# A change to a kernel

A Trainium2 kernel in Tile. Each change is traced through the code before it is run; then its result is given, and at the end why.

## The inputs

From the reference program:

~~~python
D_MODEL = 1024
BATCH = 1
SEQ = 1024
DEPTH = 1
RWKV_HEADS = 8
RWKV_HD = 64
RWKV_W = RWKV_HEADS * RWKV_HD
DECAY_LORA = 64
ICLR_LORA = 64
VRES_LORA = 32
GATE_LORA = 128
LNX_EPS = 64e-5
SB_HEADS = 8
SB_HD = 64
SB_W = SB_HEADS * SB_HD
SB_BLOCK = 128
MEM_LEN = 256
MEM_HEADS = 4
MEM_HD = 128
MEM_W = MEM_HEADS * MEM_HD
N_BRANCH = 3
BRANCH_W = 512
D_FF = 2816
CONV_W = 3
NORM_EPS = 1e-6
RWKV_SPLITS = (RWKV_W, RWKV_W, RWKV_W, DECAY_LORA, ICLR_LORA, GATE_LORA)
RWKV_COLS = sum(RWKV_SPLITS)
IN_COLS = RWKV_COLS + 3 * SB_W + MEM_W + N_BRANCH * D_MODEL
kernel_name = "hybrid_rwkv7_stickbreak_memxattn_convffn"
~~~

The reference program's inputs, by name, type and shape:

~~~text
x: float32 [1, 1024, 1024]
mem: float32 [1, 256, 1024]
norm1_g: float32 [1, 1024]
w_in: float32 [1, 1024, 6912]
shift_mu: float32 [1, 1792]
decay_w0: float32 [1, 512]
decay_w2: float32 [1, 64, 512]
iclr_a0: float32 [1, 512]
iclr_a2: float32 [1, 64, 512]
gate_g2: float32 [1, 128, 512]
k_k: float32 [1, 512]
k_a: float32 [1, 512]
r_k: float32 [1, 8, 64]
lnx_g: float32 [1, 512]
lnx_b: float32 [1, 512]
vres_v0: float32 [0, 512]
vres_v1: float32 [0, 512, 32]
vres_v2: float32 [0, 32, 512]
sb_q_norm_g: float32 [1, 64]
sb_k_norm_g: float32 [1, 64]
mem_norm_g: float32 [1, 1024]
w_mem_kv: float32 [1, 1024, 1024]
mem_q_norm_g: float32 [1, 128]
mem_k_norm_g: float32 [1, 128]
w_branch: float32 [1, 3, 512, 1024]
w_out: float32 [1, 1024, 1024]
norm2_g: float32 [1, 1024]
w_up: float32 [1, 1024, 5632]
conv_w: float32 [1, 3, 5632]
conv_b: float32 [1, 5632]
w_down: float32 [1, 2816, 1024]
~~~

## The kernel

This version passes the check below. Parts that the changes do not touch are left out, as marked.

~~~python
import itertools
import math
from contextlib import ExitStack
import numpy as np
import concourse.bass as bass
import concourse.tile as tile
from concourse import mybir
from concourse._compat import with_exitstack
F32 = mybir.dt.float32
F32R = mybir.dt.float32r
BF16 = mybir.dt.bfloat16
AF = mybir.ActivationFunctionType
ALU = mybir.AluOpType
AX = mybir.AxisListType
T = 1024
D = 1024
# ... lines 17 to 20 left out
NF = FF // 128
# ... lines 22 to 25 left out
PCOLS = {}
_n = 0
for _name, _w in (
    ("g1", 8), ("mu", 14), ("w0", 4), ("a0", 4), ("k_k", 4), ("k_a", 4), ("r_k", 4),
    ("lnx_g", 4), ("lnx_b", 4), ("sbq", 1), ("sbk", 1), ("memg", 8), ("memq", 1),
    ("memk", 1), ("g2", 8), ("cw0", 44), ("cw1", 44), ("cw2", 44), ("cb", 44),
# ... lines 32 to 35 left out
KON = {}
_n = 0
for _name, _w in (("ident", 128), ("blk", 128), ("ones", 128), ("mm", 128), ("ind", 2), ("sb", 128)):
    KON[_name] = (_n, _w)
    _n += _w
NKON = _n
class Trunk:
    def __init__(self, ctx, tc, I, out, dbg=None):
        self.ctx, self.tc, self.nc, self.I, self.out = ctx, tc, tc.nc, I, out
        self.dbg = dbg or {}
        self.uid = 0
    def nm(self, s):
# ... lines 48 to 54 stand in the diff
        return self.pool_s.tile(shape, dt, name=self.nm(tag), tag=tag, bufs=bufs)
    def par(self, name, i=0, n=1):
        o, _ = PCOLS[name]
        return self.params[:, o + i : o + i + n]
    def load_w(self, src):
        raw = self.pool_wt.tile([128, 1024], F32, name=self.nm("wr"), tag="wr", bufs=2)
        self.nc.sync.dma_start(raw, src)
        return raw
    def split_raw(self, raw, hi, lo):
        self.nc.scalar.activation(hi, raw, AF.Copy)
        self.nc.gpsimd.tensor_tensor(lo, raw, hi.bitcast(F32), ALU.subtract)
        return hi, lo
    def split_w(self, src):
        raw = self.load_w(src)
        hi = self.pool_wt.tile([128, 1024], F32R, name=self.nm("wh"), tag="wh", bufs=2)
        lo = self.pool_wt.tile([128, 1024], F32R, name=self.nm("wl"), tag="wl", bufs=2)
        return self.split_raw(raw, hi, lo)
    def mm3(self, outs, w, x, first, last):
        for pi, (a, b) in enumerate(((0, 0), (0, 1), (1, 0))):
            for h, o in enumerate(outs):
                self.nc.tensor.matmul(o, w[a], x[b][h], start=(first and pi == 0), stop=(last and pi == 2))
    def proj(self, src):
        w = self.split_w(src)
        out = [self.ps("mm"), self.ps("mm")]
        for k in range(8):
            ks = slice(k * 128, (k + 1) * 128)
            self.mm3(out, [a[:, ks] for a in w], self.xin(k), k == 0, k == 7)
        return out
    def transpose(self, out, in_):
        n = in_.shape[0]
        self.nc.tensor.transpose(out, in_, self.ident[:n, :n])
    def setup(self):
        nc, tc = self.nc, self.tc
        E = self.ctx.enter_context
        self.pool_c = E(tc.tile_pool(name="const", bufs=1))
        self.bufs_p = {"mm": 4, "g": 4}
        self.pool_ps = E(tc.tile_pool(name="psum", bufs=4, space=bass.MemoryType.PSUM))
        self.pool_d = E(tc.tile_pool(name="dram", bufs=1, space=bass.MemoryType.DRAM))
        self.pool_wt = E(tc.tile_pool(name="weights", bufs=2))
        self.pool_s = E(tc.tile_pool(name="small", bufs=2))
# ... lines 95 to 100 left out
        self.ident, self.blk, self.ones = kon("ident"), kon("blk"), kon("ones")
# ... lines 102 to 109 left out
        self.x2d = self.pool_d.tile([8, 128, 1024], F32, name="x2d")
        self.khd = self.pool_d.tile([128, 1024], F32, name="khd")
        self.vmd = self.pool_d.tile([128, 1024], F32, name="vmd")
        self.ggd = self.pool_d.tile([4, 2, 128, 1024], F32, name="ggd")
    def consts(self):
        nc = self.nc
        self.half = self.pool_c.tile([128, 16], F32, name="half")
        nc.vector.memset(self.half, -0.5)
# ... lines 118 to 121 left out
        nc.vector.tensor_scalar(self.omm, self.par("mu", 0, 14), -1.0, 1.0, ALU.mult, ALU.add)
        self.omka = self.pool_c.tile([128, 4], F32, name="omka")
        nc.vector.tensor_scalar(self.omka, self.par("k_a", 0, 4), -1.0, 1.0, ALU.mult, ALU.add)
# ... lines 125 to 128 left out
    def rsqrt(self, out, ss, n, scale, eps):
        nc = self.nc
        t = self.small("rs", [128, 16])
        nc.vector.tensor_scalar(t[:, :n], ss, scale, eps, ALU.mult, ALU.add)
        nc.gpsimd.tensor_tensor(out, t[:, :n], self.half[:, :n], ALU.pow)
    def startup(self):
        nc = self.nc
        self.xhi, self.xlo, sqs, ws = [], [], [], []
        first = (12, 13, 4)
        for k in range(8):
            if k < 6 and k % 2 == 0:
                raww = self.load_w(self.I["w_in"][first[k // 2]])
            raw = self.t4("at")
            nc.sync.dma_start(raw, self.I["xT"][k * 128 : (k + 1) * 128, :])
            hi = self.pool_x.tile([128, 1024], F32R, name=f"xhi{k}")
            lo = self.pool_x.tile([128, 1024], F32R, name=f"xlo{k}")
            nc.scalar.activation(hi, raw, AF.Copy, scale=self.par("g1", k))
            nc.vector.scalar_tensor_tensor(lo, raw, self.par("g1", k), hi.bitcast(F32), ALU.mult, ALU.subtract)
            self.xhi.append(hi)
            self.xlo.append(lo)
            if k < 6 and k % 2 == 0:
                if k < 4:
                    hi = self.pool_wt.tile([128, 1024], F32R, name=self.nm("wh"), tag="wh", bufs=2)
                    lo = self.pool_wt.tile([128, 1024], F32R, name=self.nm("wl"), tag="wl", bufs=2)
                else:
                    hi, lo = self.t4(dt=F32R), self.t4(dt=F32R)
# ... lines 155 to 160 stand in the diff
        nc.sync.dma_start(self.lora, self.I["lora"])
        self.seg = self.t4("A")
        nc.sync.dma_start(self.seg, self.I["seg"])
        self.xin = lambda k: [[t[k][:, h * 512 : (h + 1) * 512] for h in range(2)] for t in (self.xhi, self.xlo)]
        pps = [[self.ps(t), self.ps(t)] for t in ("mm", "mm", "g")]
        for k in range(8):
            ks = slice(k * 128, (k + 1) * 128)
            for w, pp in zip(ws, pps):
# ... lines 169 to 176 stand in the diff
        self.rsc2 = self.pool_c.tile([128, 8], F32, name="rsc2")
        nc.vector.tensor_tensor(self.rsc2, self.rsc, self.rsc, ALU.mult)
        self.rbc = self.pool_x.tile([128, 1024], F32, name="rbc")
        ex = self.t4("at")
        for j in range(8):
            nc.scalar.activation(ex[:, j * 128 : (j + 1) * 128], self.ones, AF.Copy, scale=self.rsc[:, j : j + 1])
        for h in range(2):
            pt = self.ps("g")
            for j in range(4):
                self.transpose(pt[:, j * 128 : (j + 1) * 128], ex[:, (h * 4 + j) * 128 : (h * 4 + j + 1) * 128])
            nc.scalar.activation(self.rbc[:, h * 512 : (h + 1) * 512], pt, AF.Copy)
        self.wa = self.shifted(12, "A", pps[0])
        nc.scalar.activation(self.wa[0:64], self.wa[0:64], AF.Tanh)
        self.sg = self.shifted(13, "A", pps[1])
        nc.scalar.activation(self.sg, self.sg, AF.Sigmoid)
        return self.shifted(4, "at", pps[2])
    def shifted(self, ti, tag, pp=None):
        nc = self.nc
        pp = pp or self.proj(self.I["w_in"][ti])
        pr = self.t4(n=1026)
        nc.vector.memset(pr[:, 0:1], 0.0)
        for h in range(2):
            nc.vector.tensor_tensor(pr[:, 1 + h * 512 : 1 + (h + 1) * 512], pp[h], self.rbc[:, h * 512 : (h + 1) * 512], ALU.mult)
        tmp = self.t4()
        nc.scalar.activation(tmp[:, :1024], pr[:, 0:1024], AF.Copy, scale=self.par("mu", ti))
        out = self.t4(tag, n=1024)
        nc.vector.scalar_tensor_tensor(out[:, :1024], pr[:, 1:1025], self.omm[:, ti : ti + 1], tmp[:, :1024], ALU.mult, ALU.add)
        return out
    def bcast_heads(self, f, tag="w4"):
# ... lines 206 to 212 left out
        for h in range(2):
            pt = self.ps("g")
            for j in range(4):
                self.transpose(pt[:, j * 128 : (j + 1) * 128], ex[:, (h * 4 + j) * 128 : (h * 4 + j + 1) * 128])
            out.append(pt)
        return out
    def head_ss(self, sq):
        nc = self.nc
        pst = self.ps("g")
# ... lines 222 to 235 left out
    def rwkv_prep(self, p, krv):
# ... lines 237 to 251 left out
        nc.scalar.activation(kp, a, AF.Identity, scale=self.par("k_a", p), bias=self.omka[:, p : p + 1])
# ... lines 253 to 260 left out
        pst = self.head_ss(P)
# ... lines 262 to 269 left out
        for h, hs in enumerate(halves):
            pt = self.ps("g")
# ... lines 272 to 282 left out
        nc.scalar.activation(g, g, AF.Copy, scale=self.par("lnx_g", p))
# ... lines 284 to 290 left out
        nc.scalar.activation(Q, cc, AF.Exp, scale=EXPM, bias=self.offs[:, 1:2])
        nc.vector.memset(P[:, 0:1], 0.0)
        bc = self.bcast_heads(inv, "qk")
        kk, b = k, a
# ... lines 295 to 298 left out
        for h, hs in enumerate(halves):
# ... lines 300 to 304 left out
            nc.vector.scalar_tensor_tensor(ra4[:, :, 1], self.c8(P[:, hs]), -1.0, self.c8(kk[:, hs]), ALU.mult, ALU.mult)
            nc.vector.tensor_scalar(ra4[:, :, 1, 0], self.c8(kk[:, hs])[:, :, 0], -math.exp(OFF), None, ALU.mult)
            self.spill(p, h, 0, ra)
            bp = self.t4("qk")
            nc.gpsimd.tensor_tensor(
                self.c8(bp), self.c8(bk), pc[:, h * 8 : h * 8 + 8].unsqueeze(2).to_broadcast([128, 8, 128]), ALU.mult)
            for f in range(2):
                mt = self.t4("qk")
                mt4 = mt.rearrange("p (c h t) -> p c h t", c=4, h=2)
                pm = [self.ps("g"), self.ps("g")]
                for c in range(4):
                    o = (f * 4 + c) * 128
                    for h2 in range(2):
                        q = slice(h2 * 64, h2 * 64 + 64)
                        nc.tensor.matmul(pm[h2][:, c * 128 : (c + 1) * 128], bk[q, o : o + 128], ra[q, o : o + 128], start=True, stop=True)
                for h2 in range(2):
                    nc.vector.tensor_tensor(
                        mt4[:, :, h2], pm[h2].rearrange("p (c t) -> p c t", c=4),
# ... lines 323 to 326 left out
                for h2 in range(2):
                    i0 = p * 32 + h2 * 16 + h * 8 + f * 4
                    nc.sync.dma_start(self.mad[i0 : i0 + 4].rearrange("c s t -> s c t"), mt4[0:64, :, h2, 64:128])
                yield
            bt = self.t4("qk")
            for f in range(2):
                pt = self.ps("g")
                for c in range(4):
                    self.transpose(pt[:, c * 128 : (c + 1) * 128], bp[:, (f * 4 + c) * 128 : (f * 4 + c + 1) * 128])
                nc.scalar.activation(bt[:, f * 512 : (f + 1) * 512], pt, AF.Copy)
            self.spill(p, h, 256, bt)
            yield
        nc.sync.dma_start(self.inst[p * 32 : p * 32 + 32], self.mad[p * 32 : p * 32 + 32])
    def inverse(self):
        nc = self.nc
# ... lines 342 to 348 stand in the diff
        nc.vector.memset(X.rearrange("p s t -> p (s t)")[:, 0 : 64 * 64 : 65], 1.0)
        for p in range(4):
            for h2 in range(2):
                for cc in range(2):
                    i0 = p * 32 + h2 * 16 + cc
                    nc.sync.dma_start(self.td[p, :, :, cc * 128 + h2 * 64 : cc * 128 + h2 * 64 + 64], X[i0 : i0 + 15 : 2])
# ... lines 355 to 361 stand in the diff
                nc.gpsimd.memset(U[p][i], 0.0)
        for g in range(NG):
            Ls, VTs = [], []
            for p in range(4):
                L = self.t4("at")
                nc.sync.dma_start(L[:, :1024], self.scr[p, g])
                VT = self.t4("qk", n=512)
                nc.sync.dma_start(VT[64:128, 0:256].rearrange("s (c i) -> s c i", c=2), self.vd[p, g].rearrange("(c s) i -> s c i", c=2))
                nc.sync.dma_start(VT[0:64, 256:512], self.td[p, g])
                Ls.append(L)
                VTs.append(VT)
            for cc in range(2):
                for p in range(4):
                    c = 2 * g + cc
                    L, VT = Ls[p], VTs[p]
# ... lines 377 to 381 left out
                    tt = VT[0:64, 256 + cc * 128 : 256 + (cc + 1) * 128]
                    hq = [slice(0, 64), slice(64, 128)]
                    pb = self.ps("g")
                    if c:
                        nc.tensor.matmul(pb[0:64, 0:128], ra[:, 64:128], Uo, start=True, stop=False)
                    for h2, q in enumerate(hq):
                        nc.tensor.matmul(pb[0:64, q], M[64:128, h2 * 128 + 64 : h2 * 128 + 128], wv[64:128, q], start=(c == 0), stop=(c == 0 or h2 == 1))
                    v1 = self.small("v1", [64, 128], bufs=4)
                    nc.vector.tensor_copy(v1, pb[0:64, 0:128])
                    for h2, q in enumerate(hq):
                        nc.tensor.matmul(pb[0:64, 128 + h2 * 64 : 192 + h2 * 64], tt[:, q], v1[:, q], start=True, stop=True)
                    nc.scalar.activation(wv[0:64], pb[0:64, 128:256], AF.Copy)
                    if c < NC - 1:
                        for h2, q in enumerate(hq):
                            nc.tensor.matmul(pb[q, 256:320], bt[:, q], wv[:, q], start=True, stop=True)
                        for h2, q in enumerate(hq):
                            nc.vector.scalar_tensor_tensor(Un[q, q], Uo[q, q], self.pc[p][q, c : c + 1], pb[q, 256:320], ALU.mult, ALU.add)
                    yo = pb[cc * 64 : cc * 64 + 64, 320:448]
                    if c:
                        nc.tensor.matmul(yo, ra[:, 0:64], Uo, start=True, stop=False)
                    for h2, q in enumerate(hq):
                        nc.tensor.matmul(yo[:, q], M[:, h2 * 128 : h2 * 128 + 64], wv[:, q], start=(c == 0), stop=(c == 0 or h2 == 1))
                    nc.scalar.activation(self.y[p][cc * 64 : cc * 64 + 64, g * 128 : (g + 1) * 128], yo, AF.Copy)
# ... lines 405 to 439 stand in the diff
        for jg in range(2):
            out = [self.ps("mm"), self.ps("mm"), self.ps("mm"), self.ps("mm")]
            for kt in range(4):
                hi, lo = self.split_w(self.I["w_v"][kt])
                for kk in range(2):
                    k = kt * 2 + kk
                    w = slice(kk * 512, (kk + 1) * 512)
                    for j in range(4):
                        js = slice((jg * 4 + j) * 128, (jg * 4 + j + 1) * 128)
                        for pi, (a, b) in enumerate(((self.xhi, hi), (self.xlo, hi), (self.xhi, lo))):
                            nc.tensor.matmul(out[j], a[k][:, js], b[:, w], start=(k == 0 and pi == 0), stop=(k == 7 and pi == 2))
            for j in range(4):
                jj = jg * 4 + j
                nc.scalar.activation(self.v[jj // 2][:, (jj % 2) * 512 : (jj % 2 + 1) * 512], out[j], AF.Copy, scale=self.rsc[:, jj : jj + 1])
            yield
    def head_norm(self, pst, nh, width, fold):
        nc = self.nc
        n = 8 * nh
        t = self.small("hn", [128, 16])
        v3 = lambda x: x[:, :n].rearrange("p (j h) -> p j h", j=8)
        b3 = lambda x: x.unsqueeze(2).to_broadcast([128, 8, nh])
        nc.vector.tensor_tensor(v3(t), v3(pst), b3(self.rsc2), ALU.mult)
        f = self.small("hf", [128, 16], bufs=4)
        self.rsqrt(f[:, :n], t[:, :n], n, 1.0 / width, 1e-6)
        nc.vector.scalar_tensor_tensor(v3(f), v3(f), fold, b3(self.rsc), ALU.mult, ALU.mult)
        return f
    def sb_qk(self, p, out):
        nc = self.nc
        pp = self.proj(self.I["w_in"][18 + p])
        sq, kr = self.t4(), self.t4()
        for h in range(2):
            hs = slice(h * 512, (h + 1) * 512)
            nc.scalar.activation(sq[:, hs], pp[h], AF.Square)
            nc.scalar.activation(kr[:, hs], pp[h], AF.Copy, scale=self.par("sbk"))
        fk = self.head_norm(self.head_ss(sq), 2, SBD, 1.0)
        yield
        bc = self.bcast_heads(fk)
        khi, klo = self.t4("qk", F32R, 1024), self.t4("qk", F32R, 1024)
        for h in range(2):
            hs = slice(h * 512, (h + 1) * 512)
            nc.vector.tensor_tensor(kr[:, hs], kr[:, hs], bc[h], ALU.mult)
            nc.scalar.activation(khi[:, hs], kr[:, hs], AF.Copy)
            nc.vector.tensor_tensor(klo[:, hs], kr[:, hs], khi[:, hs].bitcast(F32), ALU.subtract)
        pp = self.proj(self.I["w_in"][14 + p])
        sq = self.t4()
        qhi, qlo = self.t4("qk", F32R, 1024), self.t4("qk", F32R, 1024)
        for h in range(2):
            hs = slice(h * 512, (h + 1) * 512)
            nc.scalar.activation(sq[:, hs], pp[h], AF.Square)
            nc.scalar.activation(qhi[:, hs], pp[h], AF.Copy, scale=self.par("sbq"))
            nc.vector.scalar_tensor_tensor(qlo[:, hs], pp[h], self.par("sbq"), qhi[:, hs].bitcast(F32), ALU.mult, ALU.subtract)
        f = self.head_norm(self.head_ss(sq), 2, SBD, SBD ** -0.5)
        nf = self.small("nf", [128, 16])
        nc.vector.tensor_scalar(nf, f, -1.0, None, ALU.mult)
        out.extend((qhi, qlo, khi, klo, f, nf))
        yield
    def sb_attn(self, p, qk):
# ... lines 497 to 499 left out
        st = {}
        def front(u):
            half, h2, b = units[u]
# ... lines 503 to 505 left out
            sn, sp = self.t4("at", n=1024), self.t4("at", n=1024)
# ... lines 507 to 520 left out
        def back(u):
            half, h2, b = units[u]
            q = slice(h2 * 64, h2 * 64 + 64)
            W = (b + 1) * 128
            at, sp = st.pop(u)
            if h2 == 0 and b % 4 == 0:
                st["py"] = self.ps("mm")
            py = st["py"]
            for w0 in range(0, W, 512):
                w1 = min(w0 + 512, W)
                pt = self.ps("g")
# ... lines 532 to 547 left out
        for u in range(len(units) + SK):
# ... lines 549 to 552 left out
            yield
    def mem_kv(self):
        nc = self.nc
        mhi, mlo, sqs = [], [], []
        for i in range(2):
            raw, sq = self.t4(), self.t4()
            hi, lo = self.t4("qk", F32R), self.t4("qk", F32R)
            nc.sync.dma_start(raw[:, :1024], self.I["memT"][:, i * 1024 : (i + 1) * 1024])
            nc.scalar.activation(sq[:, :1024], raw[:, :1024], AF.Square)
            for kk in range(4):
                ks = slice(kk * 256, (kk + 1) * 256)
                g = self.par("memg", i * 4 + kk)
                nc.scalar.activation(hi[:, ks], raw[:, ks], AF.Copy, scale=g)
                nc.vector.scalar_tensor_tensor(lo[:, ks], raw[:, ks], g, hi[:, ks].bitcast(F32), ALU.mult, ALU.subtract)
            mhi.append(hi)
            mlo.append(lo)
            sqs.append(sq)
        pst = self.ps("g")
        for j in range(2):
            for k in range(8):
                o = (k % 4) * 256 + j * 128
                nc.tensor.matmul(pst[:, j : j + 1], sqs[k // 4][:, o : o + 128], self.ones[:, 0:1], start=(k == 0), stop=(k == 7))
        rm = self.small("rm", [128, 2], bufs=1)
        self.rsqrt(rm, pst[:, :2], 2, 1.0 / D, 1e-6)
        rm2 = self.small("rm2", [128, 2], bufs=1)
        nc.vector.tensor_tensor(rm2, rm, rm, ALU.mult)
        def mx(t, k, cs):
            o = (k % 4) * 256
            return t[k // 4][:, o + cs.start : o + cs.stop]
        vm = self.t4()
        pv = [self.ps("mm"), self.ps("mm")]
        for kt in range(4):
            whi, wlo = self.split_w(self.I["w_mv"][kt])
            for kk in range(2):
                k = kt * 2 + kk
                ws = slice(kk * 512, (kk + 1) * 512)
                for j in range(2):
# ... lines 590 to 595 stand in the diff
        yield
        sq, kr = self.t4(), self.t4()
        for h in range(4):
            hs = slice(h * 256, (h + 1) * 256)
            w = self.split_w(self.I["w_mk"][h])
            pk = self.ps("mm")[:, :256]
            for k in range(8):
                ks = slice(k * 128, (k + 1) * 128)
                self.mm3([pk], [a[:, ks] for a in w], [[mx(t, k, slice(0, 256))] for t in (mhi, mlo)], k == 0, k == 7)
            nc.scalar.activation(sq[:, hs], pk, AF.Square)
            nc.scalar.activation(kr[:, hs], pk, AF.Copy, scale=self.par("memk"))
            yield
        pst = self.ps("g")
        for h in range(4):
            for j in range(2):
                i = h * 2 + j
                nc.tensor.matmul(pst[:, i : i + 1], sq[:, i * 128 : (i + 1) * 128], self.ones[:, 0:1], start=True, stop=True)
        fk = self.small("hf", [128, 16], bufs=4)
        f3 = fk[:, :8].rearrange("p (h j) -> p h j", j=2)
        b3 = lambda x: x.unsqueeze(1).to_broadcast([128, 4, 2])
        t = self.small("hn", [128, 16])
        nc.vector.tensor_tensor(t[:, :8].rearrange("p (h j) -> p h j", j=2), pst[:, :8].rearrange("p (h j) -> p h j", j=2), b3(rm2), ALU.mult)
        self.rsqrt(fk[:, :8], t[:, :8], 8, 1.0 / 128, 1e-6)
# ... lines 619 to 621 left out
        for i in range(2):
            hs = slice(i * 512, (i + 1) * 512)
            pt = self.ps("g")
            for j in range(4):
                self.transpose(pt[:, j * 128 : (j + 1) * 128], ex[:, (i * 4 + j) * 128 : (i * 4 + j + 1) * 128])
            nc.vector.tensor_tensor(kr[:, hs], kr[:, hs], pt, ALU.mult)
        nc.sync.dma_start(self.khd, kr)
        yield
    def mem_load(self):
        nc = self.nc
        kr, self.vm = self.t4("A"), self.t4("A")
        self.kx = [self.t4("A", F32R), self.t4("A", F32R)]
# ... lines 634 to 637 left out
    def mem_q(self, h, out):
        nc = self.nc
        pp = self.proj(self.I["w_in"][26 + h])
        sq = self.t4()
        qhi, qlo = self.t4("qk", F32R), self.t4("qk", F32R)
        for i in range(2):
            hs = slice(i * 512, (i + 1) * 512)
            nc.scalar.activation(sq[:, hs], pp[i], AF.Square)
            nc.scalar.activation(qhi[:, hs], pp[i], AF.Copy, scale=self.par("memq"))
            nc.vector.scalar_tensor_tensor(qlo[:, hs], pp[i], self.par("memq"), qhi[:, hs].bitcast(F32), ALU.mult, ALU.subtract)
        pst = self.ps("g")
        for j in range(8):
            nc.tensor.matmul(pst[:, j : j + 1], sq[:, j * 128 : (j + 1) * 128], self.ones[:, 0:1], start=True, stop=True)
        f = self.head_norm(pst, 1, 128, 128 ** -0.5)
        out.extend((qhi, qlo, f))
        yield
    def mem_attn(self, h, q):
# ... lines 655 to 658 left out
        def front(i):
            e = self.t4("at")
            sm = self.small("sm", [128, 4])
            for b2 in range(2):
# ... lines 663 to 672 left out
                for u in range(2):
                    o = (b2 * 2 + u) * 256
                    nc.scalar.activation(
                        e[:, o : o + 256], pz[:, u * 256 : (u + 1) * 256], AF.Exp, bias=nb[:, u : u + 1],
                        scale=f[:, fs.start + u : fs.start + u + 1], accum_out=sm[:, b2 * 2 + u : b2 * 2 + u + 1])
# ... lines 678 to 682 left out
        def back(i):
            e = es[i]
            pT = self.t4("at")
            for j in range(2):
                pt = self.ps("g")
# ... lines 688 to 690 left out
            py = self.ps("mm")
# ... lines 692 to 700 left out
    def split_y(self, ys):
        nc = self.nc
        hi = self.pool_a.tile([128, 4, 1024], F32R, name=self.nm("yhi"), tag="inst")
# ... lines 704 to 710 left out
    def load_y(self, b):
        ys = []
# ... lines 713 to 717 left out
    def gate(self, b, d):
        nc = self.nc
        pp = self.proj(self.I["w_in"][30 + b * 8 + d])
# ... lines 721 to 727 left out
        out = [self.ps("mm"), self.ps("mm")]
# ... lines 729 to 732 left out
    def gate_store(self, b, ds):
        for d in ds:
            g = self.gate(b, d)
            self.nc.sync.dma_start(self.gsd[b, d], g)
            self.stored.add((b, d))
            yield
# ... lines 739 to 744 left out
    def branch(self, b, first):
        nc = self.nc
        y = self.load_y(b)
        for d in range(8):
            g = self.gate_get(b, d)
            if d % 2 == 0:
                w = self.split_w(self.I["w_br"][b, d // 2])
            pp = self.branch_mm(b, d, w, y)
            for h in range(2):
                hs = slice(h * 512, (h + 1) * 512)
                nc.vector.tensor_tensor(g[:, hs], pp[h], g[:, hs], ALU.mult)
            if not first:
                o = self.t4()
                nc.sync.dma_start(o, self.mrd[d])
                nc.gpsimd.tensor_tensor(g, g, o, ALU.add)
            nc.sync.dma_start(self.mrd[d], g)
            yield
    def branch_last(self):
        nc = self.nc
        y = self.split_y(self.yT)
        self.mg = [[[self.pool_l.tile([128, 2, 512], F32R, name=f"mg{i}_{h}_{k}", tag="l4") for k in range(4)] for h in range(2)] for i in range(2)]
        for d in range(8):
            if d % 2 == 0:
                w = self.split_w(self.I["w_br"][0, d // 2])
            g, o = self.t4(), self.t4()
            nc.sync.dma_start(g, self.gsd[0, d])
            nc.sync.dma_start(o, self.mrd[d])
            pp = self.branch_mm(0, d, w, y)
            for h in range(2):
                hs = slice(h * 512, (h + 1) * 512)
                nc.vector.tensor_tensor(g[:, hs], pp[h], g[:, hs], ALU.mult)
                nc.vector.tensor_tensor(g[:, hs], g[:, hs], o[:, hs], ALU.add)
                hi = self.mg[0][h][d // 2][:, d % 2]
                nc.scalar.activation(hi, g[:, hs], AF.Copy)
                nc.vector.tensor_tensor(self.mg[1][h][d // 2][:, d % 2], g[:, hs], hi.bitcast(F32), ALU.subtract)
    def r4(self, tag="r4", dt=F32, n=1024):
# ... lines 781 to 841 stand in the diff
            nc.scalar.activation(u[:, 2 + h * 512 : 2 + (h + 1) * 512], pp[h], AF.Copy)
            nc.scalar.activation(c[:, hs], pp[h], AF.Identity, scale=self.par("cw2", ti), bias=self.par("cb", ti))
        nc.vector.scalar_tensor_tensor(c, u[:, 1:1025], self.par("cw1", ti), c, ALU.mult, ALU.add)
        nc.vector.scalar_tensor_tensor(c, u[:, 0:1024], self.par("cw0", ti), c, ALU.mult, ALU.add)
        return c
    def ffn(self):
        nc = self.nc
        acc = []
        for tt in range(8):
            a = self.pool_l.tile([128, 1024], F32, name=f"acc{tt}", tag="l4")
            nc.sync.dma_start(a, self.x2d[tt])
            acc.append(a)
        G = 2
        def up(g):
            act, wd = [], []
            for i in range(G):
                f = g * G + i
                cg = self.conv(f)
                cv = self.conv(NF + f)
                sg = self.r4("cv")
                nc.scalar.activation(sg, cg, AF.Sigmoid)
                nc.vector.tensor_tensor(cg, cg, sg, ALU.mult)
                nc.vector.tensor_tensor(cg, cg, cv, ALU.mult)
                hi, lo = self.r4("act", F32R), self.r4("act", F32R)
                nc.scalar.activation(hi, cg, AF.Copy)
                nc.vector.tensor_tensor(lo, cg, hi.bitcast(F32), ALU.subtract)
                act.append((hi, lo))
            for i in range(G):
                wd.append(self.split_raw(self.load_w(self.I["w_down"][g * G + i]), self.r4("wd", F32R), self.r4("wd", F32R)))
            return act, wd
        def down(g, act, wd):
            for tt in range(8):
                tl = slice(tt * 128, (tt + 1) * 128)
                pp = [self.ps("g"), self.ps("g")]
                for i in range(G):
                    self.mm3(pp, [a[:, tl] for a in act[i]], [[w[:, n * 512 : (n + 1) * 512] for n in range(2)] for w in wd[i]], i == 0, i == G - 1)
                for n in range(2):
                    ns = slice(n * 512, (n + 1) * 512)
                    nc.vector.tensor_tensor(acc[tt][:, ns], pp[n], acc[tt][:, ns], ALU.add)
                if g == NF // G - 1:
                    nc.sync.dma_start(self.out[0, tl, :], acc[tt])
        prev = up(0)
        for g in range(1, NF // G + 1):
            cur = up(g) if g < NF // G else None
            down(g - 1, *prev)
            prev = cur
    def weave(self, main, filler, ratio, off=300):
        acc = 0.0
        it = iter(main)
        while True:
            with self.tc.high_priority(offset=off):
                if next(it, self) is self:
                    return
            acc += ratio
            while acc >= 1.0:
                acc -= 1.0
                next(filler, None)
    def run(self):
        nc, tc = self.nc, self.tc
# ... lines 901 to 908 stand in the diff
        drain = lambda g: [None for _ in g]
        chain = itertools.chain
        self.pool_w = sw.enter_context(tc.tile_pool(name="w1", bufs=1, side="right"))
        krv, qk, mq = ([[] for _ in range(4)] for _ in range(3))
        krv[0].append(self.startup())
        drain(self.rwkv_proj(0, krv[0]))
        for p in range(4):
# ... lines 916 to 951 stand in the diff
    f = lambda a: np.ascontiguousarray(np.asarray(a))
    g = {k: np.asarray(v) for k, v in inputs.items()}
    col = lambda a, n: a.reshape(n, 128).T
    w_in = g["w_in"][0]
    cw = g["conv_w"][0]
    par = np.concatenate([
        col(g["norm1_g"][0], 8), col(g["shift_mu"][0], 14), col(g["decay_w0"][0], 4), col(g["iclr_a0"][0], 4),
        col(g["k_k"][0], 4), col(g["k_a"][0], 4), col(g["r_k"][0].reshape(-1), 4), col(g["lnx_g"][0], 4), col(g["lnx_b"][0], 4),
        np.tile(g["sb_q_norm_g"][0], 2)[:, None], np.tile(g["sb_k_norm_g"][0], 2)[:, None], col(g["mem_norm_g"][0], 8),
        g["mem_q_norm_g"][0][:, None], g["mem_k_norm_g"][0][:, None], col(g["norm2_g"][0], 8),
        col(cw[0], 44), col(cw[1], 44), col(cw[2], 44), col(g["conv_b"][0], 44)], axis=1)
# ... lines 963 to 969 left out
    put("ones", 1.0)
    s, t = (i % 64)[:, None], (i % 64)[None, :]
    mm = np.where(i[None, :] < 64, s <= t, s < t)
    put("mm", mm)
    put("ind", (i[:, None] // 64 == np.arange(2)[None, :]))
    tiles = lambda w, n: w.reshape(8, 128, n, 128).transpose(2, 1, 0, 3).reshape(n, 128, 1024)
# ... lines 976 to 978 left out
    return {
# ... lines 980 to 982 left out
        "params": f(par),
# ... lines 984 to 995 left out
def build(nc, arrays, dbg_shapes=None):
    I = {k: nc.dram_tensor(f"in_{k}_dram", a.shape, mybir.dt.from_np(a.dtype), kind="ExternalInput").ap() for k, a in arrays.items()}
    out = nc.dram_tensor("out_0_dram", (1, T, D), F32, kind="ExternalOutput").ap()
    dbg = {k: nc.dram_tensor(f"dbg_{k}", s, F32, kind="ExternalOutput").ap() for k, s in (dbg_shapes or {}).items()}
# ... lines 1000 to 1009 left out
~~~

## The check

Each version is built for the chip and then run in the instruction-level simulator with its race detector on. The run must end, and the outputs must be finite and agree with the reference within bounds. A version can fail by a data race, a semaphore race, a deadlock, NaN or inf, wrong values, a read of memory that it has not written, or a refusal by the build. The simulator fills memory that was never written with NaN and refuses most reads of bytes that still belong to an earlier tile. Tile gives a tile its slot at its first write; tiles of one tag take their slots in the order in which the code first writes them, while other ready work may be reordered; a deadlock over slots is found when the kernel is built. The race detector takes semaphore waits and drains, with what follows from them, as order. Queue order serves between TensorE's matmuls and transposes, except in the row-tile case below; on another engine it does not order a compute instruction's write after an earlier compute instruction's read, whatever the distance. It also counts as data races, when nothing orders them, two engines on one PSUM bank and 32-partition quadrant, reads included; two matmuls from different row tiles of one tiling mode into one bank and quadrant; and two Pool instructions in which different Q7 cores both read or both write the same 16 partitions, the cores being counted from each operand's start partition. A wait on an engine's compute instruction covers its earlier compute instructions. Most reads of SBUF or PSUM bytes last written under another tensor's name are refused, padding included.

## Change 1, to the kernel above

~~~diff
--- before.py
+++ after.py
@@ -48,7 +48,8 @@
         self.uid += 1
         return f"{s}_{self.uid}"
     def t4(self, tag="w4", dt=F32, n=1024):
-        return self.pool_w.tile([128, n], dt, name=self.nm(tag), tag=tag, bufs=self.bufs_w[tag])
+        pool = self.pool_a if tag in ("A", "it") else self.pool_w
+        return pool.tile([128, n], dt, name=self.nm(tag), tag=tag, bufs=self.bufs_w[tag])
     def ps(self, tag="g"):
         return self.pool_ps.tile([128, 512], F32, name=self.nm(tag), tag=tag, bufs=self.bufs_p[tag])
     def small(self, tag, shape, dt=F32, bufs=2):
@@ -155,6 +156,8 @@
                 ws.append(self.split_raw(raww, hi, lo))
             sq = self.t4("qk")
             nc.scalar.activation(sq, raw, AF.Square)
+            if k:
+                nc.vector.tensor_tensor(sq, sq, sqs[-1], ALU.add)
             sqs.append(sq)
         nc.sync.dma_start(self.kon, self.I["kon"])
         self.lora = self.t4("A")
@@ -169,8 +172,7 @@
                 self.mm3(pp, [a[:, ks] for a in w], self.xin(k), k == 0, k == 7)
         pst = self.ps("g")
         for j in range(8):
-            for k in range(8):
-                nc.tensor.matmul(pst[:, j : j + 1], sqs[k][:, j * 128 : (j + 1) * 128], self.ones[:, 0:1], start=(k == 0), stop=(k == 7))
+            nc.tensor.matmul(pst[:, j : j + 1], sqs[-1][:, j * 128 : (j + 1) * 128], self.ones[:, 0:1], start=True, stop=True)
         self.consts()
         self.rsc = self.pool_c.tile([128, 8], F32, name="rsc")
         self.rsqrt(self.rsc, pst[:, :8], 8, 1.0 / D, 1e-6)
@@ -342,7 +344,7 @@
         X = self.inst
         for s in range(1, 63):
             n = 63 - s
-            tmp = self.pool_a.tile([128, 1024], F32, name=self.nm("it"), tag="it")
+            tmp = self.t4("it")
             tv = tmp[:, : s * n].rearrange("p (j t) -> p j t", j=s)
             nc.vector.tensor_tensor(tv, X[:, 0:s, s : s + 1].to_broadcast([128, s, n]), X[:, s : s + 1, s + 1 : 64].to_broadcast([128, s, n]), ALU.mult)
             nc.vector.tensor_tensor(X[:, 0:s, s + 1 : 64], X[:, 0:s, s + 1 : 64], tv, ALU.add)
@@ -355,7 +357,7 @@
     def stage2(self):
         nc = self.nc
         self.y = [self.t4("qk") for _ in range(4)]
-        ut = self.pool_a.tile([128, 8, 128], F32, name="ut", tag="it")
+        ut = self.t4("it").rearrange("p (u c) -> p u c", u=8)
         U = [[ut[:, 2 * p + i] for i in range(2)] for p in range(4)]
         for p in range(4):
             for i in range(2):
@@ -405,35 +407,39 @@
                     yield
     def group_norm(self):
         nc = self.nc
-        self.yT = []
+        self.yT, st = [], []
         for p in range(4):
             y = self.y[p]
-            y3 = y[:, :1024].rearrange("p (g i) -> p g i", i=64)
+            y3 = y.rearrange("p (g i) -> p g i", i=64)
             sm = self.small("gs", [128, 16])
             nc.vector.tensor_reduce(sm, y3, AX.X, ALU.add)
             nc.vector.tensor_scalar(sm, sm, 1.0 / 64, None, ALU.mult)
             nc.vector.tensor_tensor(y3, y3, sm.unsqueeze(2).to_broadcast([128, 16, 64]), ALU.subtract)
             sq = self.t4("at")
-            nc.scalar.activation(sq[:, :1024], y[:, :1024], AF.Square)
+            nc.scalar.activation(sq, y, AF.Square)
             vs = self.small("gs", [128, 16])
-            nc.vector.tensor_reduce(vs, sq[:, :1024].rearrange("p (g i) -> p g i", i=64), AX.X, ALU.add)
-            rs = self.small("gr", [128, 16])
+            nc.vector.tensor_reduce(vs, sq.rearrange("p (g i) -> p g i", i=64), AX.X, ALU.add)
+            rs = self.small("gr", [128, 16], bufs=4)
             self.rsqrt(rs, vs, 16, 1.0 / 64, 64e-5)
+            st.append((y, y3, rs))
+        yield
+        for p in range(4):
+            y, y3, rs = st[p]
             nc.vector.tensor_tensor(y3, y3, rs.unsqueeze(2).to_broadcast([128, 16, 64]), ALU.mult)
             gg, bg = self.t4("at"), self.t4("at")
-            nc.sync.dma_start(gg[:, :1024], self.ggd[p, 0])
-            nc.sync.dma_start(bg[:, :1024], self.ggd[p, 1])
+            nc.sync.dma_start(gg, self.ggd[p, 0])
+            nc.sync.dma_start(bg, self.ggd[p, 1])
             for h in range(2):
                 hs = slice(h * 512, (h + 1) * 512)
                 pt = self.ps("g")
                 for j in range(4):
                     self.transpose(pt[:, j * 128 : (j + 1) * 128], y[:, (h * 4 + j) * 128 : (h * 4 + j + 1) * 128])
                 nc.vector.tensor_tensor(gg[:, hs], pt, gg[:, hs], ALU.mult)
-            nc.vector.tensor_tensor(y[:, :1024], gg[:, :1024], bg[:, :1024], ALU.add)
-            gg = y
+            nc.vector.tensor_tensor(y, gg, bg, ALU.add)
             if "yr" in self.dbg:
-                nc.sync.dma_start(self.dbg["yr"][p * 128 : (p + 1) * 128, :], gg[:, :1024])
-            self.yT.append(gg)
+                nc.sync.dma_start(self.dbg["yr"][p * 128 : (p + 1) * 128, :], y)
+            self.yT.append(y)
+            yield
     def sb_v(self):
         nc = self.nc
         self.v = [self.t4("A", n=1024) for _ in range(4)]
@@ -590,6 +596,7 @@
                     js = slice(j * 128, (j + 1) * 128)
                     for pi, (a, w) in enumerate(((mhi, whi), (mlo, whi), (mhi, wlo))):
                         nc.tensor.matmul(pv[j], mx(a, k, js), w[:, ws], start=(k == 0 and pi == 0), stop=(k == 7 and pi == 2))
+            yield
         for j in range(2):
             nc.scalar.activation(vm[:, j * 512 : (j + 1) * 512], pv[j], AF.Copy, scale=rm[:, j : j + 1])
         nc.sync.dma_start(self.vmd, vm)
@@ -781,61 +788,62 @@
         return self.pool_r.tile([128, n], dt, name=self.nm(tag), tag=tag, bufs=self.bufs_r[tag])
     def out_proj(self):
         nc = self.nc
+        slots = ["qk"] * 8 + ["at"] * 6 + ["it", "sp"]
         wo = []
         for k in range(8):
-            wo.append(self.split_raw(self.load_w(self.I["w_out"][k]), self.r4(dt=F32R), self.r4(dt=F32R)))
-        self.h2 = [[], []]
-        for half in range(2):
-            for i in range(2):
-                self.h2[i].append([
-                    (self.pool_l if half else self.pool_h).tile([128, 2, 512], F32R, name=f"h2_{i}_{half}_{k}", tag="l4") for k in range(4)])
-            pre = []
-            if half == 0:
-                pre = [[self.ps(t), self.ps(t)] for t in ("mm", "mm", "g", "g")]
-                for k in range(8):
-                    for tq in range(4):
-                        self.mm3(pre[tq], [self.mg[i][0][k // 2][:, k % 2, tq * 128 : (tq + 1) * 128] for i in range(2)],
-                                 [[wo[k][i][:, n * 512 : (n + 1) * 512] for n in range(2)] for i in range(2)], k == 0, k == 7)
-            for tq in (2, 3, 0, 1) if pre else range(4):
-                tt = half * 4 + tq
-                tl = slice(tq * 128, (tq + 1) * 128)
-                if pre:
-                    pp = pre[tq]
-                else:
-                    pp = [self.ps("mm"), self.ps("mm")]
-                    for k in range(8):
-                        self.mm3(pp, [self.mg[i][half][k // 2][:, k % 2, tl] for i in range(2)],
-                                 [[wo[k][i][:, n * 512 : (n + 1) * 512] for n in range(2)] for i in range(2)], k == 0, k == 7)
-                x = self.r4("x2")
-                nc.sync.dma_start(x, self.I["x"][tt * 128 : (tt + 1) * 128, :])
-                for n in range(2):
-                    ns = slice(n * 512, (n + 1) * 512)
-                    nc.vector.tensor_tensor(x[:, ns], pp[n], x[:, ns], ALU.add)
-                nc.sync.dma_start(self.x2d[tt], x)
-                if "x2" in self.dbg:
-                    nc.sync.dma_start(self.dbg["x2"][tt * 128 : (tt + 1) * 128, :], x)
-                sq = self.r4("x2")
-                ss = self.small("ss2", [128, 1])
-                nc.scalar.activation(sq, x, AF.Square, accum_out=ss)
-                rs = self.small("rs2", [128, 1])
-                self.rsqrt(rs, ss, 1, 1.0 / D, 1e-6)
-                nc.scalar.activation(sq, x, AF.Copy, scale=rs)
-                for kb in range(2):
-                    pt = self.ps("g")
-                    for kk in range(4):
-                        k = kb * 4 + kk
-                        self.transpose(pt[:, kk * 128 : (kk + 1) * 128], sq[:, k * 128 : (k + 1) * 128])
-                    for kk in range(4):
-                        k = kb * 4 + kk
-                        src = pt[:, kk * 128 : (kk + 1) * 128]
-                        hi = self.h2[0][half][k // 2][:, k % 2, tl]
-                        nc.scalar.activation(hi, src, AF.Copy, scale=self.par("g2", k))
-                        nc.vector.scalar_tensor_tensor(self.h2[1][half][k // 2][:, k % 2, tl], src, self.par("g2", k), hi.bitcast(F32), ALU.mult, ALU.subtract)
+            hl = [self.t4(slots[2 * k + i], F32R) if slots[2 * k + i] != "sp" else self.pool_l.tile([128, 1024], F32R, name="wo_sp", bufs=1) for i in range(2)]
+            wo.append(self.split_raw(self.load_w(self.I["w_out"][k]), *hl))
+        h2h = self.pool_a.tile([128, 4, 2, 512], F32R, name="h2h", tag="inst")
+        half0 = [[h2h[:, k] for k in range(4)], [self.t4("A", F32R).rearrange("p (k t) -> p k t", k=2) for k in range(4)]]
+        half1 = [[self.pool_l.tile([128, 2, 512], F32R, name=f"h2_{i}_{k}", tag="l4") for k in range(4)] for i in range(2)]
+        self.h2 = [[half0[i], half1[i]] for i in range(2)]
+        def mm(tts):
+            pp = [[self.ps("mm"), self.ps("mm")] for _ in tts]
+            for k in range(8):
+                for tt, o in zip(tts, pp):
+                    tl = slice((tt % 4) * 128, (tt % 4 + 1) * 128)
+                    self.mm3(o, [self.mg[i][tt // 4][k // 2][:, k % 2, tl] for i in range(2)],
+                             [[wo[k][i][:, n * 512 : (n + 1) * 512] for n in range(2)] for i in range(2)], k == 0, k == 7)
+            return pp
+        def post(tt, pp):
+            half, tl = tt // 4, slice((tt % 4) * 128, (tt % 4 + 1) * 128)
+            x = self.t4()
+            nc.sync.dma_start(x, self.I["x"][tt * 128 : (tt + 1) * 128, :])
+            for n in range(2):
+                ns = slice(n * 512, (n + 1) * 512)
+                nc.vector.tensor_tensor(x[:, ns], pp[n], x[:, ns], ALU.add)
+            nc.sync.dma_start(self.x2d[tt], x)
+            if "x2" in self.dbg:
+                nc.sync.dma_start(self.dbg["x2"][tt * 128 : (tt + 1) * 128, :], x)
+            sq = self.t4()
+            ss = self.small("ss2", [128, 1])
+            nc.scalar.activation(sq, x, AF.Square, accum_out=ss)
+            rs = self.small("rs2", [128, 1])
+            self.rsqrt(rs, ss, 1, 1.0 / D, 1e-6)
+            nc.scalar.activation(sq, x, AF.Copy, scale=rs)
+            for kb in range(2):
+                pt = self.ps("g")
+                for kk in range(4):
+                    k = kb * 4 + kk
+                    self.transpose(pt[:, kk * 128 : (kk + 1) * 128], sq[:, k * 128 : (k + 1) * 128])
+                for kk in range(4):
+                    k = kb * 4 + kk
+                    src = pt[:, kk * 128 : (kk + 1) * 128]
+                    hi = self.h2[0][half][k // 2][:, k % 2, tl]
+                    nc.scalar.activation(hi, src, AF.Copy, scale=self.par("g2", k))
+                    nc.vector.scalar_tensor_tensor(self.h2[1][half][k // 2][:, k % 2, tl], src, self.par("g2", k), hi.bitcast(F32), ALU.mult, ALU.subtract)
+        first = mm((0, 1))
+        pend = [(0, first[0]), (1, first[1])]
+        for tt in range(2, 8):
+            post(*pend.pop(0))
+            pend.append((tt, mm((tt,))[0]))
+        for x in pend:
+            post(*x)
         self.xin = lambda k: [[self.h2[i][h][k // 2][:, k % 2] for h in range(2)] for i in range(2)]
     def conv(self, ti):
         nc = self.nc
         pp = self.proj(self.I["w_up"][ti])
-        u, c = self.r4("u", n=1026), self.r4("cv")
+        u, c = self.r4("cv", n=1026), self.r4("cv")
         nc.vector.memset(u[:, 0:2], 0.0)
         for h in range(2):
             hs = slice(h * 512, (h + 1) * 512)
@@ -901,8 +909,8 @@
         self.setup()
         sx, sw, sl, sr = ExitStack(), ExitStack(), ExitStack(), ExitStack()
         self.pool_x = sx.enter_context(tc.tile_pool(name="xp", bufs=1))
-        self.pool_a = sw.enter_context(tc.tile_pool(name="ap", bufs=1, side="right"))
-        self.bufs_w = {"w4": 3, "A": 4, "qk": 8, "at": 6, "ys": 1}
+        self.pool_a = sr.enter_context(tc.tile_pool(name="ap", bufs=1, side="right"))
+        self.bufs_w = {"w4": 3, "A": 4, "qk": 8, "at": 6, "ys": 1, "it": 1}
         self.pc = [self.pool_a.tile([128, NC], F32, name=f"pc{p}") for p in range(4)]
         self.inst = self.pool_a.tile([128, 64, 64], F32, name="inst", tag="inst")
         self.stored = set()
@@ -916,36 +924,39 @@
             f = self.rwkv_proj(p + 1, krv[p + 1]) if p < 3 else self.sb_v()
             self.weave(self.rwkv_prep(p, krv[p]), f, 0.3)
             drain(f)
-        drain(self.sb_qk(0, qk[0]))
-        gates = chain(self.gate_store(1, range(8)), self.gate_store(2, range(4)))
+        gates = chain(self.gate_store(1, range(8)), self.gate_store(2, range(8)))
         take = lambda n: itertools.islice(gates, n)
+        def mix(a, b):
+            for _ in a:
+                yield
+                next(b, None)
+                yield
+        drain(mix(self.sb_qk(0, qk[0]), take(2)))
         for p in range(4):
-            f = chain(self.sb_qk(p + 1, qk[p + 1]), take(2)) if p < 3 else chain(self.mem_kv(), self.mem_q(0, mq[0]), take(1))
-            self.weave(self.sb_attn(p, qk[p]), f, 0.22 if p < 3 else 0.5)
+            f = mix(self.sb_qk(p + 1, qk[p + 1]), take(2)) if p < 3 else mix(self.mem_kv(), take(5))
+            self.weave(self.sb_attn(p, qk[p]), f, 0.22 if p < 3 else 1.0)
             drain(f)
         self.inverse()
         self.mem_load()
+        drain(self.mem_q(0, mq[0]))
         for h in range(4):
-            f = chain(self.mem_q(h + 1, mq[h + 1]), take(1)) if h < 3 else take(2)
+            f = chain(self.mem_q(h + 1, mq[h + 1]), take(0)) if h < 3 else take(2)
             self.weave(self.mem_attn(h, mq[h]), f, 0.5)
             drain(f)
-        f = chain(self.branch(1, True), self.branch(2, False), self.gate_store(0, range(8)))
+        f = chain(self.branch(1, True), self.branch(2, False))
         for _ in range(2):
             next(f)
-        self.weave(self.stage2(), f, 0.2)
-        with tc.high_priority(offset=300):
-            self.group_norm()
+        self.weave(self.stage2(), f, 0.25)
         drain(f)
+        self.weave(self.group_norm(), self.gate_store(0, range(8)), 1.7)
         sx.close()
         self.pool_l = sl.enter_context(tc.tile_pool(name="l4", bufs=16))
         self.branch_last()
+        self.out_proj()
         sw.close()
-        self.bufs_r = {"r4": 16, "x2": 2, "u": 2, "cv": 4, "act": 6, "wd": 6}
-        self.pool_h = sr.enter_context(tc.tile_pool(name="h2", bufs=8, side="right"))
-        with tc.tile_pool(name="r4", bufs=16, side="right") as self.pool_r:
-            self.out_proj()
-        with tc.tile_pool(name="ff", bufs=2, side="right") as self.pool_r:
-            self.ffn()
+        self.bufs_r = {"cv": 5, "act": 6, "wd": 6}
+        self.pool_r = sr.enter_context(tc.tile_pool(name="ff", bufs=2, side="right"))
+        self.ffn()
         sr.close()
         sl.close()
 def layout(inputs):
~~~

### Trace

1. Hunks in diff order.
 - `t4`: tags "A" and "it" now come from `pool_a`, the rest from `pool_w`.
 - `startup`: a VectorE running sum over the "qk" tiles `sq`; eight matmuls replace 64.
 - `inverse` and `stage2`: "it" tiles come through `t4`; `ut` is a rearranged 1024-column tile.
 - `group_norm`: becomes a two-phase generator, with "gr" given 4 slots.
 - `mem_kv`: a yield inside the `kt` loop, with PSUM `pv` held.
 - `out_proj`: rewritten on "qk", "at", "it", `wo_sp`, "inst", "A" and "l4"; PSUM "mm" and "g".
 - `conv`: `u` moves to tag "cv".
 - `run`: pool lifetimes, gate scheduling, and the order of `out_proj` and `sw.close()`.

2. Pool lifetimes. Does an "A" or "inst" tile outlive its pool? `pool_a` enters `sr` on the right before `pool_w` enters `sw`. `sw.close()` runs after `out_proj`, then "ff" opens above `pool_a` in `sr`. That is stack order, and the h2 tiles in `pool_a` remain valid in `ffn` until `sr.close()`. No printed line uses `pool_h` any more, and `r4` is called only after `pool_r` is opened.

3. Space. In `out_proj`, `pool_l` is 16 x 4096 + 4096 = 69632 bytes, the same as the printed `pool_x` contents (16 split tiles plus `rbc`). "A" only changes owner, and "it" stays in `pool_a`. In `ffn`, the "ff" pool, with slots padded to 32 bytes, is 5 x 4128 + 12 x 4096 = 69792. The printed `pool_w` is 3 x 4128 + 14 x 4096 = 69728 plus "ys". Any real "ys" slot is larger than the 64-byte difference, so the peak stays at the earlier phase, which is unchanged.

4. Startup sum. At k=0 `sq` is only squared; at k=1 VectorE adds `sqs[0]`; at k=7 `sqs[-1]` holds all eight squares. ACT writes and DVE then rewrites one tile, an ordinary dependency for which a wait is generated. Eight "qk" slots hold eight tiles. Each column j gets one `start=True, stop=True` matmul and nothing accumulates, so clearing the bank's bits costs nothing: the Trainium skill's PSUM page says `first_mm` clears bits, not data.

5. "it". In `inverse` the largest s*n is 31 x 32 = 992, inside 1024 columns. `ut` is 8 x 128 = 1024. All eight [128,128] parts are cleared by `nc.gpsimd.memset(U[p][i], 0.0)`, so the off-diagonal blocks are written before `Uo` is read.

6. `group_norm`. Four `rs` tiles live across the first yield in 4 "gr" slots; each is read in phase two. Five yields at ratio 1.7 give fillers 1, 2, 2, 1, 2 = 8, by remainders 0.7, 0.4, 0.1, 0.8, 0.5. So `gate_store(0, range(8))` writes all of `gsd[0, d]` before `branch_last` reads d=7, and before `sx.close()` takes away `xhi`.

7. Other gates. Takes are 2 + 2+2+2 + 5 + 0+0+0 + 2 = 15 of 16. `sb_qk` has two yields, so `mix` pulls both; `mem_kv` has 4+1+4+1 = 10, enough for five. Only (2,7) is missing. Is it read unwritten? `gate_get` is left out, but `self.stored` records stores, and the earlier code left (2,4..7) out of its takes' twelve, so live gates in `branch(2)` belong to its use. They run while `pool_x` is open, since `drain(f)` precedes `sx.close()`.

8. PSUM "mm" in the last `sb_attn` weave. `pv` holds 2 of 4 across the new yield. Ratio 1.0 gives `kt`=0, gate, `kt`=1, gate, and so on. A gate's `proj` takes 2, and `py` takes 1 across eight back units. The demand is five on four: can this lock? The second bank of a gate's `pp` waits for `py`. The end of `py` needs later `sb_attn` units, which may be scheduled ahead as other ready work; they need "at" and "g" slots in the printed lines, none of them from `wr`, `wh` or `wl`. Those weight slots do clog: the blocked gate holds one `wh`, the next gate the other, and `kt`=3 waits. Yet `py` needs none of them, so it releases, the gate runs, and `pv` follows. A cycle would need the gate's output tile to share a tag with something before the end of `py`; those lines (721 to 727, 532 to 547) are left out. On the printed lines no cycle closes, but this remains the tightest place.

9. `out_proj` weights. "qk" x 8 for k=0..3, "at" x 6 for k=4..6, "it" and `wo_sp` for k=7. The `yT` "qk" tiles are last read in `split_y`, which is earlier. `post` uses only "w4": x0, sq0, x1, then sq1 reuses x0 once its store and Copy are done. No ring is overdrawn. Untagged `wo_sp` gets its own slot, as `xhi{k}` must for eight to live in a `bufs=1` pool.

10. `out_proj` order. `mm((0,1))` takes four "mm"; then `post(0)` frees two before `mm(2)`, and so on up to `post(6)`, `post(7)`. Half-1 h2 tiles take "l4" slots first in `post(4)`, at tt=6. The half-0 `mg` tiles had their last read in `mm(3)`, at tt=3, freeing eight of sixteen. `acc` then takes the eight half-1 `mg` slots after `mm(7)`. Half-0 high parts use "inst" (4 x 2 x 512 x 4 = 16 KiB, the size of `inst`) after `yhi` is finished; the low parts use four "A" tiles.

11. h2 contents. Tokens tt=0..3 fill columns 0..511 of every k of half 0, and tt=4..7 of half 1, before `xin` is read in `ffn`. `hi` is F32R and written by ACT; `lo` by VectorE, with one PSUM tensor input `src`. The operands are legal.

12. `conv`. Tiles u, c, u, c, sg fill five "cv" slots. The next u waits for the first u, whose last read is the `cw0` line. `u` is written over 0..1 by memset and 2..1025 by ACT, so no stale padding is read.

13. Weighing. No certain fault appears. The riskiest new use is the `pv` banks held across gates (step 8); it is closed by `py` draining through `sb_attn` work that needs no further "mm" bank. Next is half-1 h2 on "l4", closed by `mm(3)` coming before `post(4)`. The forecast is a pass, with a slot deadlock as the main alternative.

Verdict before the run: it passes the check (chance of passing: 72 in 100).

### Result

The version passed the check.

## Why change 1 passed

A near version deadlocked:

~~~text
DeadlockException: Deadlock detected!
Tile qk_341_2037 (needed by I-2039, InstTensorTensor from kernel.py::304) is waiting for a slot of tag 'qk' of pool 'w1' (bufs=8); all of that tag's slots are held by qk_277_1715, qk_283_1729, qk_284_1732, qk_285_1733, qk_326_1946, qk_327_1947, qk_334_2011, qk_335_2012.
Tile wh_479_2834 (needed by I-2836, InstActivation from kernel.py::65) is waiting for a slot of tag 'wh' of pool 'weights' (bufs=2); all of that tag's slots are held by wh_409_2430, wh_443_2616.
Tile wr_533_3155 (needed by I-3156, InstDMACopy from kernel.py::62) is waiting for a slot of tag 'wr' of pool 'weights' (bufs=2); all of that tag's slots are held by wr_478_2832, wr_508_3020.
[cut]
~~~

From that version to this one:

~~~diff
--- before.py
+++ after.py
@@ -923,6 +923,4 @@
         for p in range(4):
             f = self.rwkv_proj(p + 1, krv[p + 1]) if p < 3 else self.sb_v()
-            if p == 3:
-                f = chain(self.sb_qk(0, qk[0]), f)
             self.weave(self.rwkv_prep(p, krv[p]), f, 0.3)
             drain(f)
@@ -934,4 +932,5 @@
                 next(b, None)
                 yield
+        drain(mix(self.sb_qk(0, qk[0]), take(2)))
         for p in range(4):
             f = mix(self.sb_qk(p + 1, qk[p + 1]), take(2)) if p < 3 else mix(self.mem_kv(), take(5))
~~~

The tag that the message names first is "qk", with eight slots. `sb_qk` puts `qhi`, `qlo`, `khi` and `klo` there and returns them through `out.extend`, so all four stay held until `sb_attn` has used them. `rwkv_prep` takes "qk" slots too: `bcast_heads(inv, "qk")`, `bp`, two `mt`, `bt`.

In this version `drain(mix(self.sb_qk(0, qk[0]), take(2)))` comes after the loop over `rwkv_prep`, so the four long-lived tiles follow its requests. Later the printed demand is four from `qk[p]` plus four from `qk[p+1]`, or from the `hi` and `lo` pairs of `mem_kv`: eight.

The near version chained `sb_qk(0, qk[0])` as filler into `rwkv_prep(3, ...)`. Its message shows `qk_341_2037` waiting with all eight slots held. The names `qk_326_1946`, `qk_327_1947` and `qk_334_2011`, `qk_335_2012` fit `khi`, `klo` and `qhi`, `qlo`: `sb_qk` makes six names between the pairs ("wr", "wh", "wl", two "mm" and `sq`). The waiter's line 304 falls in the left-out lines of the last `halves` loop of `rwkv_prep`; the other four holders are likely from there or from earlier in `rwkv_prep`. The `sb_qk` tiles are released only by `sb_attn(0)`, written after the `rwkv_prep` work that waits. The "wh" and "wr" waits are likely consequences. The rule, from the message and Tile's slot order: a tile whose tag's slots are all held waits until a holder of its tag is released.

On a chip. No chip run of this version is shown, and a pass in the simulator leaves that open.

The trace in hindsight. One false step was found: step 3 calls the earlier phase unchanged, but "gr" goes from two to four slots of 64 bytes, so `pool_s` grows by at least 128 bytes per partition in every phase; the build still fitted. The trace closed the risks of changed storage, but never tested "qk" between `rwkv_prep` and `sb_qk(0, ...)`, where the near version locked; its deadlock suspicion in step 8 concerned "mm" instead. Recounted and right: 69632, 69792 and 69728 bytes on the printed lines in step 3, eight fillers in step 6, 15 of 16 gates in step 7, ten yields of `mem_kv`, the tags in step 9 and the order in step 10. Steps 7, 8 and 9 rested on left-out lines (`gate_get`, the end of `gate`, the middle of `sb_attn`, the end of `split_y`). The pass settles step 8's doubt about slots for this build.

To carry over. When a generator whose tiles outlive it is moved into another generator's weave, add its long-lived tiles to the other's demand on the same tag, and check that their release does not come after the work that waits.
